# A change to a kernel

A Trainium2 kernel in Tile. Each change is traced through the code before it is run; then its result is given, and at the end why.

## The inputs

From the reference program:

~~~python
D_MODEL = 1024
BATCH = 1
SEQ = 2048
DEPTH = 1
N_MIXERS = 2
MEM_LEN = 256
GDN_HEADS = 8
GDN_HEAD_DIM = D_MODEL // GDN_HEADS
GDN_WIDTH = GDN_HEADS * GDN_HEAD_DIM
CONV_WIDTH = 4
CHUNK = 64
DIFF_HEADS = 8
DIFF_HEAD_DIM = D_MODEL // (2 * DIFF_HEADS)
DIFF_WIDTH = 2 * DIFF_HEADS * DIFF_HEAD_DIM
Q_BLOCK = 128
MEM_HEADS = 4
MEM_HEAD_DIM = 128
MEM_WIDTH = MEM_HEADS * MEM_HEAD_DIM
D_FF = 4 * D_MODEL
ALPHA = (2.0 * DEPTH) ** 0.25
BETA_INIT = (8.0 * DEPTH) ** -0.25
LN_EPS = 1e-5
RMS_EPS = 1e-6
GDN_IN = 4 * GDN_WIDTH + 2 * GDN_HEADS + MEM_WIDTH
DIFF_IN = 3 * DIFF_WIDTH + MEM_WIDTH
GDN_CAT = GDN_WIDTH + MEM_WIDTH
DIFF_CAT = DIFF_WIDTH + MEM_WIDTH
kernel_name = 'hybrid_gdn_diffattn_memxattn_deepnorm'
_drawn_inputs = setup_inputs
def setup_inputs(seed: int = 0) -> dict:
    key = jax.random.key(seed)
    ks = iter(jax.random.split(key, 40))
    nrm = lambda shape, s: jax.random.normal(next(ks), shape, jnp.float32) * s
    gain = lambda n: 1.0 + nrm((n,), 0.02)
    bias = lambda n: nrm((n,), 0.02)
    d = D_MODEL
    inp = {}
    inp['x'] = nrm((BATCH, SEQ, d), 1.0)
    inp['mem'] = nrm((BATCH, MEM_LEN, d), 1.0)
    inp['mem_ln_g'] = gain(d)
    inp['mem_ln_b'] = bias(d)
    inp['w_mem_kv'] = nrm((d, 2 * MEM_WIDTH), d ** -0.5)
    inp['l0_w_in'] = nrm((d, GDN_IN), d ** -0.5)
    inp['l0_conv_w'] = nrm((CONV_WIDTH, 3 * GDN_WIDTH), CONV_WIDTH ** -0.5)
    inp['l0_a_log'] = jnp.log(jax.random.uniform(next(ks), (GDN_HEADS,), jnp.float32, 1.0, 16.0))
    dt = jnp.exp(jax.random.uniform(next(ks), (GDN_HEADS,), jnp.float32, math.log(1e-3), math.log(1e-1)))
    inp['l0_dt_bias'] = dt + jnp.log(-jnp.expm1(-dt))
    inp['l0_gate_norm_w'] = gain(GDN_HEAD_DIM)
    inp['l0_w_out'] = nrm((GDN_CAT, d), GDN_CAT ** -0.5 * BETA_INIT)
    inp['l0_ln1_g'] = gain(d)
    inp['l0_ln1_b'] = bias(d)
    inp['l0_w_ff1'] = nrm((d, D_FF), d ** -0.5)
    inp['l0_w_ff2'] = nrm((D_FF, d), D_FF ** -0.5 * BETA_INIT)
    inp['l0_ln2_g'] = gain(d)
    inp['l0_ln2_b'] = bias(d)
    inp['l1_w_in'] = nrm((d, DIFF_IN), d ** -0.5)
    inp['l1_lambda_q1'] = nrm((DIFF_HEAD_DIM,), 0.1)
    inp['l1_lambda_k1'] = nrm((DIFF_HEAD_DIM,), 0.1)
    inp['l1_lambda_q2'] = nrm((DIFF_HEAD_DIM,), 0.1)
    inp['l1_lambda_k2'] = nrm((DIFF_HEAD_DIM,), 0.1)
    inp['l1_subln_w'] = gain(2 * DIFF_HEAD_DIM)
    inp['l1_w_out'] = nrm((DIFF_CAT, d), DIFF_CAT ** -0.5 * BETA_INIT)
    inp['l1_ln1_g'] = gain(d)
    inp['l1_ln1_b'] = bias(d)
    inp['l1_w_ff1'] = nrm((d, D_FF), d ** -0.5)
    inp['l1_w_ff2'] = nrm((D_FF, d), D_FF ** -0.5 * BETA_INIT)
    inp['l1_ln2_g'] = gain(d)
    inp['l1_ln2_b'] = bias(d)
    return inp
def setup_inputs(seed=0):
    import zlib
    import numpy as np
    out = dict(_drawn_inputs(seed))
    spreads = {}
    factors = {'mem_ln_g': 8.0,
     'mem_ln_b': 29.39,
     'l0_gate_norm_w': 26.736,
     'l0_ln1_g': 2.709,
     'l0_ln1_b': 2.8,
     'l0_ln2_g': 8.084,
     'l0_ln2_b': 8.148}
    for name, (base, spread) in spreads.items():
        noise = np.random.default_rng([zlib.crc32(name.encode()), seed]).standard_normal(out[name].shape)
        drawn = base * np.exp(spread * noise) if base else spread * noise
        out[name] = __import__('jax').numpy.asarray(drawn.astype(out[name].dtype))
    for name, factor in factors.items():
        out[name] = (out[name] * factor).astype(out[name].dtype)
    return out
~~~

## The kernel

This version passes the check below. Parts that the changes do not touch are left out, as marked.

~~~python
from contextlib import ExitStack
import concourse.bass as bass
import concourse.tile as tile
from concourse import mybir
from concourse._compat import with_exitstack
from concourse.masks import make_identity
F32 = mybir.dt.float32
F32R = mybir.dt.float32r
AF = mybir.ActivationFunctionType
ALU = mybir.AluOpType
AX = mybir.AxisListType
P = 128
TB = 512
NC = TB // P
D = 1024
KT = D // P
H = 8
MH = 4
M = 256
FF = 4096
ALPHA = 2.0 ** 0.25
LN_EPS = 1e-5
RMS_EPS = 1e-6
QO, KO, VO, ZO, AO, MO = 0, 1024, 2048, 3072, 4096, 4112
LAT = {("PE", "PE"): 0, ("DVE", "DVE"): 130, ("ACT", "ACT"): 155, ("POOL", "POOL"): 100}
LAT_FROM = {"PE": 200, "DVE": 130, "ACT": 135, "POOL": 75, "SP": 60}
MARGIN = 30
def _prod(v):
    r = 1
    for a in v:
        r *= a
    return r
class Buf:
    def __init__(self, pool, shape, dtype, tag, bufs, name):
        self.pool, self.shape, self.dtype, self.tag, self.bufs, self.name = pool, shape, dtype, tag, bufs, name
        self.ap = None
        self.psum = pool.name == "ps"
        self.users = 0
        self.end = 0
        self.held = False
        self.first = None
        self.log = []
    def get(self):
        if self.ap is None:
            self.ap = self.pool.tile(list(self.shape), self.dtype, tag=self.tag, name=self.name, bufs=self.bufs)
        return self.ap
class Ref:
    def __init__(self, buf, shape, steps=(), keys=None):
        self.buf, self.shape, self.steps, self.keys = buf, tuple(shape), steps, keys
    def _with(self, shape, *step):
        return Ref(self.buf, shape, self.steps + (step,), self.keys)
    def __getitem__(self, idx):
        ix = idx if isinstance(idx, tuple) else (idx,)
        shape = []
        for i, n in enumerate(self.shape):
            if i >= len(ix):
                shape.append(n)
            elif isinstance(ix[i], slice):
                shape.append(len(range(*ix[i].indices(n))))
        return self._with(shape, "__getitem__", (idx,), {})
    def rearrange(self, pat, **kw):
        lhs, rhs = (self._groups(x) for x in pat.split("->"))
        size = dict(kw)
        for g, n in zip(lhs, self.shape):
            known = _prod([size[a] for a in g if a in size])
            for a in g:
                if a not in size:
                    size[a] = n // known
        return self._with([_prod([size[a] for a in g]) for g in rhs], "rearrange", (pat,), kw)
    @staticmethod
    def _groups(x):
# ... lines 72 to 82 left out
        return out
    def unsqueeze(self, ax):
        return self._with(self.shape[:ax] + (1,) + self.shape[ax:], "unsqueeze", (ax,), {})
    def to_broadcast(self, shape):
        return self._with(shape, "to_broadcast", (shape,), {})
    def partition_broadcast(self, n):
        return self._with((n,) + self.shape, "partition_broadcast", (n,), {})
    def bitcast(self, dt):
        return self._with(self.shape, "bitcast", (dt,), {})
    def part(self, *keys):
        return Ref(self.buf, self.shape, self.steps, frozenset(keys))
    def get(self):
        a = self.buf.get()
        for m, args, kw in self.steps:
            a = getattr(a, m)(*args, **kw)
        return a
# ... lines 99 to 101 left out
class Recorder:
    def __init__(self, nc, tc):
        self.nc, self.tc, self.ops, self.shift = nc, tc, [], 0
        self.tags = {}
        for attr, eng in (("vector", "DVE"), ("scalar", "ACT"), ("gpsimd", "POOL"), ("tensor", "PE"), ("sync", "SP")):
            setattr(self, attr, _Engine(self, getattr(nc, attr), eng))
    def buf(self, pool, shape, dtype, tag, bufs, name):
        b = Buf(pool, shape, dtype, tag, bufs, name)
        self.tags.setdefault((pool.name, tag), []).append(b)
        return Ref(b, shape)
    def add(self, eng, fn, name, args, kw):
        o = Op()
        o.i, o.eng, o.fn, o.args, o.kw = len(self.ops), eng, fn, args, kw
# ... lines 115 to 182 left out
    def issue(self):
# ... lines 184 to 197 left out
        def ahead(b):
            v, h = order[b.key], head[b.key]
            while h < len(v) and v[h].held:
                h += 1
            head[b.key] = h
            c = 0
            while v[h] is not b:
                c += not v[h].held
                h += 1
            return c
        def place(o):
            for b in o.bufs:
                if not b.held:
                    if len(slots[b.key]) <= ahead(b):
                        wait[b.key].append(o)
                        return
                    b.held = True
                    b.since = heapq.heappop(slots[b.key])
                    again(b.key)
                o.ready = max(o.ready, b.since)
            heapq.heappush(soon[o.eng], (o.ready, o.i, o))
        def again(k):
            if wait[k]:
                w, wait[k] = sorted(set(wait[k]), key=lambda q: q.i), []
                for q in w:
                    pending.append(q)
# ... lines 224 to 272 left out
        self.total = max(o.end for o in out)
        res = lambda v: v.get() if isinstance(v, Ref) else v
        with self.tc.manual_schedule():
            for o in out:
                o.fn(*[res(a) for a in o.args], **{k: res(v) for k, v in o.kw.items()})
class _Engine:
    def __init__(self, rec, real, eng):
        self._rec, self._real, self._eng = rec, real, eng
    def __getattr__(self, name):
        fn = getattr(self._real, name)
        def call(*args, **kw):
            self._rec.add(self._eng, fn, name, args, kw)
        return call
@with_exitstack
def hybrid_layer(
    ctx: ExitStack,
    tc: tile.TileContext,
    x: bass.AP,
    xt: bass.AP,
# ... lines 292 to 307 left out
    ln2_g: bass.AP,
    ln2_b: bass.AP,
    out: bass.AP,
):
    nc = tc.nc
    S = x.shape[1]
    NB = S // TB
    xtd = xt.rearrange("(k p) s -> p k s", p=P)
    xd = x.rearrange("b (t p) d -> (b t) p d", p=P)
    od = out.rearrange("b (t p) d -> (b t) p d", p=P)
    cst = ctx.enter_context(tc.tile_pool(name="cst", bufs=1))
    wp = ctx.enter_context(tc.tile_pool(name="wp", bufs=1))
    tp = ctx.enter_context(tc.tile_pool(name="tp", bufs=1))
    sp = ctx.enter_context(tc.tile_pool(name="sp", bufs=1))
    sm = ctx.enter_context(tc.tile_pool(name="sm", bufs=1))
    ps = ctx.enter_context(tc.tile_pool(name="ps", bufs=1, space=bass.MemoryType.PSUM))
    dr = ctx.enter_context(tc.tile_pool(name="dr", bufs=2, space=bass.MemoryType.DRAM))
    NW, NR = 4, 3
    BUFS = {"d": 12, "th": 2, "s0": 8, "s1": 8, "on": 1}
    PBUFS = {"acc": 3, "ga0": 1, "ga1": 1, "pb": 2, "m": 1}
    def slot(name, tag="s0", dt=F32, shape=(P, TB)):
        return rec.buf(sp, shape, dt, tag, BUFS[tag], name)
    def small(name, shape, bufs=3, dt=F32):
        return rec.buf(sm, shape, dt, name, bufs, name)
    def bank(name, tag):
        return rec.buf(ps, (P, TB), F32, tag, PBUFS[tag], name)
    def v4(ap):
        return ap.rearrange("p (c f) -> p c f", c=NC)
    ident = cst.tile([P, P], F32, name="ident")
    make_identity(nc, ident)
    ones = cst.tile([P, P], F32, name="ones")
    nc.gpsimd.memset(ones, 1.0)
    triu = cst.tile([P, P], F32, name="triu")
    nc.gpsimd.affine_select(out=triu, in_=ones, compare_op=ALU.is_ge, fill=0.0,
                            base=0, pattern=[[1, P]], channel_multiplier=-1)
    zero = cst.tile([P, P], F32, name="zero")
    nc.gpsimd.memset(zero, 0.0)
    m_at = cst.tile([P, P], F32, name="m_at")
    nc.gpsimd.affine_select(out=m_at, in_=zero, compare_op=ALU.is_ge, fill=-1e30,
                            base=0, pattern=[[1, P]], channel_multiplier=-1)
    m_l = cst.tile([P, P], F32, name="m_l")
    nc.gpsimd.affine_select(out=m_l, in_=zero, compare_op=ALU.is_gt, fill=1e30,
                            base=0, pattern=[[-1, P]], channel_multiplier=1)
    half = cst.tile([P, 2], F32, name="half")
    nc.vector.reduce_sum(out=half, in_=ident.rearrange("p (q h i) -> p h q i", h=2, i=16),
                         axis=AX.XY)
    i16 = cst.tile([P, 16], F32, name="i16")
    nc.vector.reduce_sum(out=i16, in_=ident.rearrange("p (b i) -> p i b", i=16), axis=AX.X)
    mhalf = cst.tile([P, 4], F32, name="mhalf")
    nc.gpsimd.memset(mhalf, -0.5)
    gnw = cst.tile([P, 1], F32, name="gnw")
    nc.scalar.dma_start(out=gnw, in_=gate_norm_w.rearrange("(p o) -> p o", o=1))
    gnwh = cst.tile([P, 1], F32, name="gnwh")
    nc.vector.tensor_scalar_mul(gnwh, gnw, 0.5)
    dtb = cst.tile([P, H], F32, name="dtb")
    nc.scalar.dma_start(out=dtb, in_=dt_bias.partition_broadcast(P))
    alog = cst.tile([P, H], F32, name="alog")
    nc.scalar.dma_start(out=alog, in_=a_log.partition_broadcast(P))
    cw = cst.tile([P, 96], F32, name="cw")
    nc.scalar.dma_start(out=cw, in_=conv_w)
    rec = Recorder(nc, tc)
    BN_DIM = nc.vector.BN_STATS_DIM
    nc = rec
    state = [rec.buf(cst, (P, P), F32, "state%d" % h, 1, "state") for h in range(H)]
    for h in range(H):
        nc.gpsimd.memset(state[h], 0.0)
    nea = rec.buf(cst, (P, H), F32, "nea", 1, "nea")
    halo = rec.buf(cst, (P, 24, 3), F32, "halo", 1, "halo")
    nc.gpsimd.memset(halo, 0.0)
    NI = 1
    inv = []
    for i in range(NI):
        d = {}
        for n, f in (("XB", P), ("LB", P), ("L32", 64), ("X32", 64), ("X64", 64), ("Q", 64)):
            d[n] = rec.buf(cst, (P, NC, f), F32, n + str(i), 1, n)
            nc.gpsimd.memset(d[n], 0.0)
        inv.append(d)
    mscr = rec.buf(dr, (MH, P, 2 * M), F32, "mscr", 1, "mscr")
    def split(src, hi, lo, eng=None):
        nc.scalar.copy(out=hi, in_=src)
        (eng or nc.vector).tensor_tensor(out=lo, in0=src, in1=hi.bitcast(F32), op=ALU.subtract)
    def hilo(src, eng=None):
        hi = rec.buf(wp, (P, 1024), F32R, "whi", NW, "whi")
        lo = rec.buf(wp, (P, 1024), F32R, "wlo", NW, "wlo")
        split(src, hi, lo, eng)
        return hi, lo
    def mm3(o, lh, ll, rh, rl, start, stop):
        nc.tensor.matmul(o, lh, rh, start=start, stop=False)
        nc.tensor.matmul(o, lh, rl, start=False, stop=False)
        nc.tensor.matmul(o, ll, rh, start=False, stop=stop)
    def load_cols(w, u, eng=None):
        rt = rec.buf(wp, (P, 1024), F32, "wraw", NR, "wraw")
        nc.sync.dma_start(out=rt, in_=w[u])
        hi, lo = hilo(rt, eng)
        return hi.rearrange("p (k f) -> p k f", k=KT), lo.rearrange("p (k f) -> p k f", k=KT)
    def load_rows(w, u, nh):
        rt = rec.buf(wp, (P, 1024), F32, "wraw", NR, "wraw")
        nc.sync.dma_start(out=rt, in_=w[u, nh])
        hi, lo = hilo(rt)
        return hi.rearrange("p (k f) -> p k f", k=2), lo.rearrange("p (k f) -> p k f", k=2)
    def load_bcast(v, name):
        t = tok_tile(name)
        nc.sync.dma_start(out=t, in_=v.partition_broadcast(P))
        return t
    def layer_norm(y, g, b, dst=None):
        st = small("bn", [P, 2, BN_DIM])
        for i in range(2):
            nc.vector.bn_stats(out=st[:, i], in_=y[:, i * 512:(i + 1) * 512].part(i))
        mv = small("mv", [P, 2])
        nc.vector.bn_aggr(out=mv, in_=st)
        ve = small("ve", [P, 1])
        nc.gpsimd.tensor_scalar_add(ve, mv[:, 1:2], LN_EPS)
        rs = small("rs", [P, 1])
        nc.gpsimd.tensor_tensor(out=rs, in0=ve, in1=mhalf[:, 0:1], op=ALU.pow)
        for i in range(2):
            c = slice(i * 512, (i + 1) * 512)
            yi = y[:, c].part(i)
            nc.vector.scalar_tensor_tensor(out=yi, in0=yi, scalar=mv[:, 0:1], in1=g[:, c],
                                           op0=ALU.subtract, op1=ALU.mult)
            nc.vector.scalar_tensor_tensor(out=yi, in0=yi, scalar=rs, in1=b[:, c],
                                           op0=ALU.mult, op1=ALU.add)
            if dst is not None:
                nc.sync.dma_start(out=dst[:, c], in_=yi)
    def tok_tile(name):
        return rec.buf(tp, (P, D), F32, "tok", 8, name)
    def to_T(y, hi, lo, t):
        for j in range(2):
            pt = bank("pt", ("ga0", "ga1", "m")[(2 * t + j) % 3])
            for k in range(4):
                nc.tensor.transpose(pt[:, k * P:(k + 1) * P], y[:, (4 * j + k) * P:(4 * j + k + 1) * P].part(j), ident)
            kk = [100 * k + t for k in range(4 * j, 4 * j + 4)]
            split(v4(pt), hi[:, 4 * j:4 * j + 4, t * P:(t + 1) * P].part(*kk), lo[:, 4 * j:4 * j + 4, t * P:(t + 1) * P].part(*kk))
    def T_tiles():
        return (rec.buf(tp, (P, KT, TB), F32R, "Thi", 1, "Thi"),
                rec.buf(tp, (P, KT, TB), F32R, "Tlo", 1, "Tlo"))
    def project(o, w, T, n=TB, t0=0):
        for k in range(KT):
            kk = [100 * k + t for t in range(t0 // P, (t0 + n) // P)]
            mm3(o, w[0][:, k], w[1][:, k], T[0][:, k, t0:t0 + n].part(*kk), T[1][:, k, t0:t0 + n].part(*kk),
                k == 0, k == KT - 1)
    def memory():
        g = load_bcast(mem_ln_g, "mlg")
        b = load_bcast(mem_ln_b, "mlb")
        mh = [slot("mTh", "s0", F32R, (P, 2, M)) for _ in range(4)]
        ml = [slot("mTl", "s1", F32R, (P, 2, M)) for _ in range(4)]
        for t in range(2):
            y = tok_tile("ym")
            nc.sync.dma_start(out=y, in_=mem[0, t * P:(t + 1) * P, :])
            layer_norm(y, g, b)
            for j in range(4):
                pt = bank("pt", ("ga0", "m", "pb", "pb")[j])
                for k in range(2):
                    nc.tensor.transpose(pt[:, k * P:(k + 1) * P], y[:, (2 * j + k) * P:(2 * j + k + 1) * P], ident)
                split(pt[:, :2 * P].rearrange("p (k f) -> p k f", k=2),
                      mh[j][:, :, t * P:(t + 1) * P], ml[j][:, :, t * P:(t + 1) * P])
        for h in range(MH):
            w = load_cols(w_mem_k, h)
            a = bank("amk", "acc")
            for k in range(KT):
                mm3(a[:, :M], w[0][:, k], w[1][:, k],
                    mh[k // 2][:, k % 2], ml[k // 2][:, k % 2], k == 0, k == KT - 1)
            st = slot("mst", "th")
            nc.scalar.copy(out=st[:, :M], in_=a[:, :M])
            nc.sync.dma_start(out=mscr[h, :, :M], in_=st[:, :M])
        av = [bank("amv", "acc") for _ in range(2)]
        for kk in range(4):
            w = load_rows(w_mem_v, kk, 0)
            for m in range(2):
                for j in range(2):
                    k = kk * 2 + j
                    mm3(av[m], mh[kk][:, j, m * P:(m + 1) * P], ml[kk][:, j, m * P:(m + 1) * P],
                        w[0][:, j], w[1][:, j], k == 0, k == KT - 1)
        for m in range(2):
            st = slot("mst", "th")
            nc.scalar.copy(out=st, in_=av[m])
            nc.sync.dma_start(out=mscr[:, :, M + m * P:M + (m + 1) * P].rearrange("h p e -> p h e"),
                              in_=st.rearrange("p (h e) -> p h e", h=MH))
    def gates(b, T):
        raw = small("abraw", [P, KT, 16], 1)
        nc.sync.dma_start(out=raw, in_=w_ab.rearrange("p (k f) -> p k f", k=KT))
        w = small("abw", [P, KT, 32], 1, F32R)
        split(raw, w[:, :, :16], w[:, :, 16:])
        a = bank("aab", "acc")
        for k in range(KT):
            nc.tensor.matmul(a[:32], w[:, k], T[0][:, k].part(*range(100 * k, 100 * k + NC)), start=k == 0, stop=False)
            nc.tensor.matmul(a[:32], w[:, k], T[1][:, k].part(*range(100 * k, 100 * k + NC)), start=False, stop=k == KT - 1)
        ab = slot("ab", "th")
        nc.scalar.copy(out=ab[:32], in_=a[:32])
        pab = bank("pab", "ga0")
        for c in range(NC):
            nc.tensor.transpose(pab[:, c * 32:(c + 1) * 32], ab[:32, c * P:(c + 1) * P], ident[:32, :32])
        pc = pab[:, :P].rearrange("p (c f) -> p f c", c=NC)
        pv = small("gab", [P, 16, NC], 1)
        nc.vector.tensor_copy(pv, pc[:, 16:])
        nc.vector.tensor_tensor(out=pv, in0=pc[:, :16], in1=pv, op=ALU.add)
        sh = [P, H, NC]
        if b == 0:
            ea = small("ea", [P, H], 1)
            nc.scalar.activation(ea, alog, AF.Exp)
            nc.vector.tensor_scalar_mul(nea, ea, -1.0)
        y = small("gy", sh, 1)
        nc.vector.tensor_tensor(out=y, in0=pv[:, 0:H], in1=dtb.unsqueeze(2).to_broadcast(sh), op=ALU.add)
        eb = small("geb", sh, 1)
        nc.scalar.activation(eb, pv[:, H:2 * H], AF.Exp, scale=-1.0)
        t = small("gt", sh, 1)
        nc.vector.scalar_tensor_tensor(out=t, in0=y, scalar=-1.0, in1=y, op0=ALU.mult, op1=ALU.max)
        e = small("ge", sh, 1)
        nc.scalar.activation(e, t, AF.Exp, scale=-1.0)
        d = small("gd", sh, 1)
        nc.vector.tensor_scalar_add(d, e, 2.0)
        nc.vector.reciprocal(d, d)
        s = small("gs", sh, 1)
        nc.vector.tensor_tensor(out=s, in0=e, in1=d, op=ALU.mult)
        z = small("gz", sh, 1)
        nc.vector.tensor_tensor(out=z, in0=s, in1=s, op=ALU.mult)
        p = small("gp", sh, 1)
        nc.vector.tensor_scalar_mul(p, z, 1.0 / 17.0)
        for q in (15.0, 13.0, 11.0, 9.0, 7.0, 5.0, 3.0):
            nc.vector.scalar_tensor_tensor(out=p, in0=p, scalar=1.0 / q, in1=z, op0=ALU.add, op1=ALU.mult)
        nc.vector.scalar_tensor_tensor(out=p, in0=p, scalar=1.0, in1=s, op0=ALU.add, op1=ALU.mult)
        r = small("gr", sh, 1)
        nc.vector.tensor_scalar_max(r, y, 0.0)
        nc.vector.scalar_tensor_tensor(out=p, in0=p, scalar=2.0, in1=r, op0=ALU.mult, op1=ALU.add)
        g = small("gg", sh, 1)
        nc.vector.tensor_tensor(out=g, in0=p, in1=nea.unsqueeze(2).to_broadcast(sh), op=ALU.mult)
        pg = bank("pg", "ga0")
        gf = g.rearrange("p h c -> p (h c)")
        nc.tensor.matmul(pg[:, 0:32], triu, gf, start=True, stop=True)
        nc.tensor.matmul(pg[:, 32:64], ones, gf, start=True, stop=True)
        G = {}
        gc = G["gc"] = small("gc", sh, 2)
        gcf = gc.rearrange("p h c -> p (h c)")
        nc.vector.tensor_copy(gcf, pg[:, 0:32])
        G["ngc"] = small("ngc", sh, 2)
        nc.vector.tensor_scalar_mul(G["ngc"], gc, -1.0)
        kd = small("gkd", sh, 1)
        nc.vector.tensor_tensor(out=kd.rearrange("p h c -> p (h c)"), in0=pg[:, 32:64], in1=gcf, op=ALU.subtract)
        G["ekd"] = small("ekd", sh, 2)
        nc.scalar.activation(G["ekd"], kd, AF.Exp)
        G["el"] = small("el", sh, 2)
        nc.scalar.activation(G["el"].rearrange("p h c -> p (h c)"), pg[:, 32:64], AF.Exp)
        eg = small("eg", sh, 1)
        nc.scalar.activation(eg, gc, AF.Exp)
        G["neg"] = small("neg", sh, 2)
        nc.vector.tensor_scalar_mul(G["neg"], eg, -1.0)
        nc.vector.tensor_scalar_add(eb, eb, 1.0)
        G["beta"] = small("beta", sh, 2)
        nc.vector.reciprocal(G["beta"], eb)
        G["betah"] = small("betah", sh, 2)
        nc.vector.tensor_scalar_mul(G["betah"], G["beta"], 0.5)
        pt = bank("pgt", "ga0")
        nc.tensor.transpose(pt[:32, :P], gcf, ident)
        gct = small("gct", [32, P], 2)
        nc.vector.tensor_copy(gct, pt[:32, :P])
        scr = rec.buf(dr, (32, P), F32, "scr", 2, "scr")
        nc.sync.dma_start(out=scr, in_=gct)
        G["scr"] = scr
        return G
    def dense(b, h, T, G, w0=None):
        res = {}
        for nm, o in (("q", QO), ("k", KO), ("v", VO), ("z", ZO)):
            w = w0 if w0 and nm == "q" else load_cols(w_in, o // P + h, nc.gpsimd)
            a = bank("a" + nm, "acc")
            project(a, w, T)
            c = slot("c" + nm, "d")
            th = slot("th", "th")
            if nm == "z":
                nc.scalar.activation(th, a, AF.Tanh, scale=0.5)
                nc.vector.scalar_tensor_tensor(out=c, in0=th, scalar=1.0, in1=a, op0=ALU.add, op1=ALU.mult)
            else:
                gi = o // P + h
                raw = rec.buf(tp, (P, TB + 3), F32, "raw", 2, "raw")
                nc.scalar.copy(out=raw[:, 3:], in_=a)
                nc.gpsimd.tensor_copy(raw[:, 0:3], halo[:, gi].part(gi))
                if b < NB - 1:
                    nc.gpsimd.tensor_copy(halo[:, gi].part(gi), raw[:, TB:TB + 3])
                nc.scalar.activation(c, a, AF.Copy, scale=cw[:, 72 + gi:73 + gi])
                for j in range(3):
                    nc.vector.scalar_tensor_tensor(out=c, in0=raw[:, j:j + TB], scalar=cw[:, j * 24 + gi:j * 24 + gi + 1],
                                                   in1=c, op0=ALU.mult, op1=ALU.add)
                nc.scalar.activation(th, c, AF.Tanh, scale=0.5)
                nc.vector.scalar_tensor_tensor(out=c, in0=th, scalar=1.0, in1=c, op0=ALU.add, op1=ALU.mult)
            res[nm] = c
        par = "ga%d" % (h % 2)
        ss = small("ss", [P, 2 * NC])
        kd = res["kd"] = slot("kd", "s%d" % (h % 2))
        for n, nm in enumerate("kq"):
            pt = bank("pt" + nm, par)
            for c in range(NC):
                nc.tensor.transpose(pt[:, c * P:(c + 1) * P], res[nm][:, c * P:(c + 1) * P], ident)
            for c in range(NC):
                j = small("j" + nm, [P, P], 1)
                nc.scalar.activation(j, pt[:, c * P:(c + 1) * P], AF.Square,
                                     accum_out=ss[:, n * NC + c:n * NC + c + 1])
            if nm == "k":
                for c in range(NC):
                    nc.scalar.activation(kd[:, c * P:(c + 1) * P], pt[:, c * P:(c + 1) * P], AF.Copy,
                                         scale=G["ekd"][:, h, c:c + 1])
        nc.gpsimd.tensor_scalar_add(ss, ss, 4 * RMS_EPS)
        rk = small("rk", [P, NC])
        nc.gpsimd.tensor_tensor(out=rk, in0=ss[:, :NC], in1=mhalf, op=ALU.pow)
        res["e4"] = small("e4", [P, NC], 4)
        nc.gpsimd.tensor_scalar_mul(res["e4"], ss[:, NC:], P * RMS_EPS)
        res["vbs"] = small("vbs", [P, NC])
        nc.gpsimd.tensor_tensor(out=res["vbs"], in0=G["betah"][:, h], in1=rk, op=ALU.mult)
        bh = res["bh"] = small("bh", [P, NC])
        nc.gpsimd.tensor_tensor(out=bh, in0=G["beta"][:, h], in1=rk, op=ALU.mult)
        nc.gpsimd.tensor_tensor(out=bh, in0=bh, in1=rk, op=ALU.mult)
        res["nbe"] = small("nbe", [P, NC], 4)
        nc.gpsimd.tensor_tensor(out=res["nbe"], in0=bh, in1=G["neg"][:, h], op=ALU.mult)
        return res
    def invert(L, par):
        Lq = small("Lq", [P, 32, NC], 2)
        for q in range(4):
            r = slice(32 * q, 32 * q + 32)
            nc.vector.tensor_copy(Lq[r].rearrange("p f c -> p c f"), L[r, :, 32 * q:32 * q + 32])
            nc.gpsimd.tensor_copy(inv[par % NI]["LB"][r, :, 32 * q:32 * q + 16], L[r, :, 32 * q:32 * q + 16])
        for p in range(2):
            nc.gpsimd.tensor_copy(inv[par % NI]["L32"][64 * p + 32:64 * p + 64, :, 32 * p:32 * p + 32],
                                  L[64 * p + 32:64 * p + 64, :, 64 * p:64 * p + 32])
        Lc = small("Lc", [P, 16, NC], 2)
        nc.vector.tensor_scalar_mul(Lc, Lq[:, 0:16], half[:, 0:1])
        nc.vector.scalar_tensor_tensor(out=Lc, in0=Lq[:, 16:32], scalar=half[:, 1:2], in1=Lc,
                                       op0=ALU.mult, op1=ALU.add)
        Xc = small("Xc", [P, 16, NC], 2)
        nc.vector.tensor_copy(Xc, i16.unsqueeze(2).to_broadcast([P, 16, NC]))
        B = small("Bc", [P, 16, NC], 2)
        for j in range(15):
            w = j + 1
            nc.vector.stream_shuffle(B[:, :w], Xc[:, :w], [j] * 16 + [16 + j] * 16)
            nc.vector.tensor_tensor(out=B[:, :w], in0=B[:, :w],
                                    in1=Lc[:, j:j + 1].to_broadcast([P, w, NC]), op=ALU.mult)
            nc.vector.tensor_tensor(out=Xc[:, :w], in0=Xc[:, :w], in1=B[:, :w], op=ALU.subtract)
        Z = small("Z32", [P, NC, 32], 2)
# ... lines 642 to 644 left out
        ZT = small("ZT32", [P, NC, 32], 2)
        nc.vector.transpose(ZT.rearrange("p c f -> p (c f)"), Z.rearrange("p c f -> p (c f)"))
        XB, LB, L32, X32, X64, Q = (inv[par % NI][n] for n in ("XB", "LB", "L32", "X32", "X64", "Q"))
        Y = slot("Y", "s%d" % par)
# ... lines 649 to 653 left out
        W = P - 16
# ... lines 655 to 657 left out
        nc.scalar.copy(out=Q[:W, :, :16], in_=pq)
# ... lines 659 to 662 left out
        Z = small("Z32", [P, NC, 32], 2)
# ... lines 664 to 666 left out
        for r in quads:
            nc.scalar.copy(out=Y3[r, :, r], in_=ZT[r])
        pq = bank("pq", "ga%d" % par)[:64, :P].rearrange("p (c f) -> p c f", c=NC)
        for c in range(NC):
            nc.tensor.matmul(pq[:, c], L32[:, c], ZT[:, c], start=True, stop=True)
        nc.scalar.copy(out=Q[:64, :, :32], in_=pq)
        pp = bank("pp", "ga%d" % par)[:64, :P].rearrange("p (c f) -> p c f", c=NC)
        for c in range(NC):
            nc.tensor.matmul(pp[:, c], X32[:, c], Q[:, c, :32], start=True, stop=True)
        for p in range(2):
            nc.vector.tensor_scalar_mul(Y3[64 * p:64 * p + 32, :, 64 * p + 32:64 * p + 64],
                                        pp[32 * p:32 * p + 32], -1.0)
        pq = bank("pq", "ga%d" % par)[:64, :2 * P].rearrange("p (c f) -> p c f", c=NC)
        for c in range(NC):
            nc.tensor.matmul(pq[:, c], L[:, c, :64], Y3[:, c, 64:], start=True, stop=True)
        px = bank("px", "ga%d" % par)[:64, :2 * P].rearrange("p (c f) -> p c f", c=NC)
        for c in range(NC):
            nc.tensor.transpose(px[:, c], Y3[:64, c, :64], ident[:64, :64])
        nc.vector.tensor_copy(X64[:64], px)
        nc.scalar.copy(out=Q[:64], in_=pq)
        pp = bank("pp", "ga%d" % par)[:64, :2 * P].rearrange("p (c f) -> p c f", c=NC)
        for c in range(NC):
            nc.tensor.matmul(pp[:, c], X64[:, c], Q[:, c], start=True, stop=True)
        nc.vector.tensor_scalar_mul(Y3[:64, :, 64:], pp, -1.0)
        return Y3
    def sumsq(p3, nm):
        o = small(nm, [P, NC])
        for c in range(NC):
            j = small("j" + nm, [P, P], 1)
            nc.scalar.activation(j, p3[:, c], AF.Square, accum_out=o[:, c:c + 1])
        return o
    def gdn_a(h, r, G):
        par = h % 2
        q, k, v, z = (r[n] for n in "qkvz")
        q3, k3, v3 = v4(q), v4(k), v4(v)
        sc = lambda n, c: G[n][:, h, c:c + 1]
        gb = slot("gb", "s%d" % par)
        nc.sync.dma_start(out=gb, in_=G["scr"][4 * h:4 * h + 4].rearrange("c i -> (c i)").partition_broadcast(P))
        gb3 = v4(gb)
        def trans(a3, nm):
            pt = bank(nm, "ga%d" % par)
            for c in range(NC):
                nc.tensor.transpose(pt[:, c * P:(c + 1) * P], a3[:, c], ident)
            return v4(pt)
        kd3 = v4(r["kd"])
        bh, vbs = r["bh"], r["vbs"]
        dl = slot("dl", "s%d" % par)
        dl3 = v4(dl)
        nc.vector.tensor_tensor(out=dl3, in0=gb3, in1=m_l.unsqueeze(1).to_broadcast([P, NC, P]), op=ALU.add)
        for c in range(NC):
            nc.scalar.activation(dl3[:, c], dl3[:, c], AF.Exp, bias=sc("gc", c), scale=-1.0)
        pkk = bank("pkk", "ga%d" % par)
        for c in range(NC):
            nc.tensor.matmul(pkk[:, c * P:(c + 1) * P], k3[:, c], k3[:, c], start=True, stop=True)
        for c in range(NC):
            nc.vector.scalar_tensor_tensor(out=dl3[:, c], in0=v4(pkk)[:, c], scalar=bh[:, c:c + 1], in1=dl3[:, c],
                                           op0=ALU.mult, op1=ALU.mult)
        Y3 = invert(dl3, par)
        pv = trans(v3, "ptv")
        vb = slot("vb", "s%d" % par)
        vb3 = v4(vb)
        for c in range(NC):
            nc.scalar.activation(vb3[:, c], pv[:, c], AF.Copy, scale=vbs[:, c:c + 1])
        at = slot("at", "s%d" % par)
        at3 = v4(at)
        nc.gpsimd.tensor_tensor(out=at3, in0=gb3, in1=m_at.unsqueeze(1).to_broadcast([P, NC, P]), op=ALU.add)
        for c in range(NC):
            nc.scalar.activation(at3[:, c], at3[:, c], AF.Exp, bias=sc("ngc", c))
        pa = bank("pqk", "ga%d" % par)
        for c in range(NC):
            nc.tensor.matmul(pa[:, c * P:(c + 1) * P], k3[:, c], q3[:, c], start=True, stop=True)
        nc.vector.tensor_tensor(out=at, in0=pa, in1=at, op=ALU.mult)
        qd = slot("qd", "s%d" % par)
        nc.scalar.activation(qd, gb, AF.Exp)
        nc.vector.tensor_tensor(out=qd, in0=qd, in1=q, op=ALU.mult)
        qd3 = v4(qd)
        return dict(k3=k3, z=z, kd3=kd3, vb3=vb3, at3=at3, qd3=qd3, Y3=Y3, nbe=r["nbe"], e4=r["e4"])
    def gdn_b(h, A, G, cat):
        k3, z, kd3, vb3, at3, qd3, Y3, nbe, e4 = (
            A[n] for n in ("k3", "z", "kd3", "vb3", "at3", "qd3", "Y3", "nbe", "e4"))
        sc = lambda n, c: G[n][:, h, c:c + 1]
        Sh = state[h]
        po = v4(bank("po", "pb"))
        for c in range(NC):
            pc = bank("pc", "pb")
            nc.tensor.matmul(pc[:, 0:P], k3[:, c], Sh, start=True, stop=True)
            nc.tensor.matmul(po[:, c], qd3[:, c], Sh, start=True, stop=False)
            R = small("R", [P, P], 2)
            nc.vector.scalar_tensor_tensor(out=R, in0=pc[:, 0:P], scalar=nbe[:, c:c + 1], in1=vb3[:, c],
                                           op0=ALU.mult, op1=ALU.add)
            nc.tensor.matmul(pc[:, P:2 * P], Y3[:, c], R, start=True, stop=True)
            vt = small("vt", [P, P], 2)
            nc.scalar.copy(out=vt, in_=pc[:, P:2 * P])
            nc.tensor.matmul(pc[:, 2 * P:3 * P], kd3[:, c], vt, start=True, stop=True)
            nc.tensor.matmul(po[:, c], at3[:, c], vt, start=False, stop=True)
            nc.vector.scalar_tensor_tensor(out=Sh, in0=Sh, scalar=sc("el", c), in1=pc[:, 2 * P:3 * P],
                                           op0=ALU.mult, op1=ALU.add)
        oss = sumsq(po, "oss")
        m4 = small("m4", [P, NC])
        nc.gpsimd.tensor_scalar_mul(m4, oss, 1.0 / P)
        nc.gpsimd.tensor_tensor(out=m4, in0=m4, in1=e4, op=ALU.add)
        ro = small("ro", [P, NC])
        nc.gpsimd.tensor_tensor(out=ro, in0=m4, in1=mhalf, op=ALU.pow)
        on = slot("on", "on")
        on3 = v4(on)
        for c in range(NC):
            nc.scalar.activation(on3[:, c], po[:, c], AF.Copy, scale=ro[:, c:c + 1])
        pt = bank("pto", "pb")
        for c in range(NC):
            nc.tensor.transpose(pt[:, c * P:(c + 1) * P], on3[:, c], ident)
        nc.vector.scalar_tensor_tensor(out=cat, in0=pt, scalar=gnwh, in1=z, op0=ALU.mult, op1=ALU.mult)
    def mem_proj(h, T):
        w = load_cols(w_in, 4 * H + h)
        a = bank("amq", "acc")
        project(a, w, T)
        t = tok_tile("mq")
        mq, mkv = t[:, :TB].part(0), t[:, TB:].part(1)
        nc.scalar.copy(out=mq, in_=a)
        nc.sync.dma_start(out=mkv, in_=mscr[h])
        return mq, mkv
    def mem_attn(h, mq, mkv, cat):
        scale = P ** -0.5
        t = tok_tile("pr")
        pr = [t[:, j * TB:(j + 1) * TB].rearrange("p (t m) -> p t m", t=2).part(j) for j in range(2)]
        for j in range(2):
            sps = bank("sps", MB).rearrange("p (t m) -> p t m", t=2)
            for t in range(2):
                c = 2 * j + t
                nc.tensor.matmul(sps[:, t], mq[:, c * P:(c + 1) * P], mkv[:, :M], start=True, stop=True)
            mx = small("mx", [P, 2])
            nc.vector.reduce_max(out=mx, in_=sps, axis=AX.X)
            nm = small("nmx", [P, 2])
            nc.vector.tensor_scalar_mul(nm, mx, -scale)
            su = small("su", [P, 2])
            for t in range(2):
                nc.scalar.activation(pr[j][:, t], sps[:, t], AF.Exp, bias=nm[:, t:t + 1], scale=scale,
                                     accum_out=su[:, t:t + 1])
            rc = small("rc", [P, 2])
            nc.vector.reciprocal(rc, su)
            for t in range(2):
                nc.vector.tensor_scalar_mul(pr[j][:, t], pr[j][:, t], rc[:, t:t + 1])
        t = tok_tile("pm")
        pm = [t[:, m * TB:(m + 1) * TB].part(m) for m in range(2)]
        for m in range(2):
            pT = bank("pmT", MB)
            for c in range(NC):
                nc.tensor.transpose(pT[:, c * P:(c + 1) * P], pr[c // 2][:, c % 2, m * P:(m + 1) * P], ident)
            nc.scalar.copy(out=pm[m], in_=pT)
        po = bank("pmo", MB)
        for m in range(2):
            nc.tensor.matmul(po, mkv[:, M + m * P:M + (m + 1) * P], pm[m], start=m == 0, stop=m == 1)
        nc.vector.tensor_copy(cat, po)
    MB = "m"
    MEM_AT = {6: 0, 7: 1, 8: 2, 9: 3}
    BT = (("ga0", "ga1", "m", "acc"), ("pb", "pb", "ga0", "ga1"))
    for b in range(NB):
        T = T_tiles()
        for j in range(KT // 2):
            xj = tok_tile("xj").rearrange("p (k f) -> p k f", k=2)
            nc.sync.dma_start(out=xj, in_=xtd[:, 2 * j:2 * j + 2, b * TB:(b + 1) * TB])
            kk = [100 * (2 * j + i) + t for t in range(NC) for i in range(2)]
            split(xj, T[0][:, 2 * j:2 * j + 2].part(*kk), T[1][:, 2 * j:2 * j + 2].part(*kk))
            if j == 0:
                w0 = load_cols(w_in, 0, nc.gpsimd)
        G = gates(b, T)
        catt = [None] * 6
        cat = [None] * 12
        def cat_slot(i):
            if catt[i // 2] is None:
                catt[i // 2] = tok_tile("cat")
            cat[i] = catt[i // 2][:, (i % 2) * TB:(i % 2 + 1) * TB].part(i % 2)
        for i in range(12):
            cat_slot(i)
# ... lines 840 to 853 left out
        def out_proj(k0, tail=None):
            ch = [slot("ch", "d", F32R) for _ in range(4)]
            cl = [slot("cl", "s%d" % (k0 // 4 % 2), F32R) for _ in range(4)]
            for k in range(4):
                split(cat[k0 + k], ch[k], cl[k])
            first = ys[0] is None
            if first:
                for t in range(NC):
                    ys[t] = tok_tile("y")
                    nc.sync.dma_start(out=ys[t], in_=xd[b * NC + t])
            ws = {}
            def part(t, nh, tag):
                a = bank("ao", tag)
                for u in range(2):
                    if (u, nh) not in ws:
                        ws[u, nh] = load_rows(w_out, k0 // 2 + u, nh)
                    for j in range(2):
                        k = 2 * u + j
                        mm3(a, ch[k][:, t * P:(t + 1) * P], cl[k][:, t * P:(t + 1) * P],
                            ws[u, nh][0][:, j], ws[u, nh][1][:, j], k == 0, k == 3)
                yh = ys[t][:, nh * 512:(nh + 1) * 512].part(nh)
                nc.vector.scalar_tensor_tensor(out=yh, in0=yh, scalar=ALPHA if first else 1.0, in1=a,
                                               op0=ALU.mult, op1=ALU.add)
# ... lines 877 to 890 left out
        def norm1(t):
            layer_norm(ys[t], g1, b1)
            to_T(ys[t], T1[0], T1[1], t)
# ... lines 894 to 896 left out
        NG = FF // 512
        for g in range(NG):
# ... lines 899 to 913 left out
            ws = {}
            def part(t, nh, a, us):
                for u in us:
                    if (u, nh) not in ws:
                        ws[u, nh] = load_rows(w_ff2, g * 2 + u, nh)
                    for j in range(2):
                        k = 2 * u + j
                        mm3(a, hh[k][:, t * P:(t + 1) * P], hl[k][:, t * P:(t + 1) * P],
                            ws[u, nh][0][:, j], ws[u, nh][1][:, j], k == 0, k == 3)
            def add(t, nh, a):
                yh = ys[t][:, nh * 512:(nh + 1) * 512].part(nh)
                nc.vector.scalar_tensor_tensor(out=yh, in0=yh, scalar=ALPHA if g == 0 else 1.0, in1=a,
                                               op0=ALU.mult, op1=ALU.add)
            if g < NG - 1:
                for nh in range(2):
                    aa = [bank("af2", BT[nh][t]) for t in range(NC)]
                    for u in range(2):
                        for t in range(NC):
                            part(t, nh, aa[t], (u,))
                    for t in range(NC):
                        add(t, nh, aa[t])
            else:
                for t in range(NC):
                    for nh in range(2):
                        a = bank("af2", BT[nh][t])
                        part(t, nh, a, (0, 1))
                        add(t, nh, a)
                    layer_norm(ys[t], g2, b2, od[b * NC + t])
    rec.issue()
def layouts(i):
    import numpy as np
    def cols(w):
        return w.reshape(KT, P, -1, P).transpose(2, 1, 0, 3).reshape(-1, P, KT * P)
    def rows(w):
        return w.reshape(-1, 2, P, w.shape[1] // 512, 512).transpose(0, 3, 2, 1, 4).reshape(-1, w.shape[1] // 512, P, 1024)
    i = {k: np.asarray(v) for k, v in i.items()}
    w = i["l0_w_in"]
    d = {
# ... lines 952 to 955 left out
        "mem_ln_b": i["mem_ln_b"],
        "w_mem_k": cols(i["w_mem_kv"][:, :MH * P]),
        "w_mem_v": rows(i["w_mem_kv"][:, MH * P:]),
        "w_in": cols(np.concatenate([w[:, :AO], w[:, MO:]], axis=1)),
        "w_ab": w[:, AO:MO].reshape(KT, P, 16).transpose(1, 0, 2).reshape(P, KT * 16),
# ... lines 961 to 966 left out
        "ln1_b": i["l0_ln1_b"],
        "w_ff1": cols(i["l0_w_ff1"]),
        "w_ff2": rows(i["l0_w_ff2"]),
        "ln2_g": i["l0_ln2_g"],
        "ln2_b": i["l0_ln2_b"],
    }
    return {k: np.ascontiguousarray(v) for k, v in d.items()}
def kernel(**inputs):
    import concourse.bacc as _bacc
    import concourse.tile as _tile
    from concourse import mybir as _mybir
    from concourse.bass_utils import run_bass_kernel_spmd as _run
    nc = _bacc.Bacc("TRN2", target_bir_lowering=False, num_devices=1)
    arrays, args = {}, []
    for name, a in layouts(inputs).items():
        arrays[f"in_{name}_dram"] = a
        args.append(nc.dram_tensor(f"in_{name}_dram", a.shape, _mybir.dt.from_np(a.dtype), kind="ExternalInput").ap())
    args.append(nc.dram_tensor("out_0_dram", arrays["in_x_dram"].shape, _mybir.dt.float32, kind="ExternalOutput").ap())
    with _tile.TileContext(nc, schedule_with_timeline_sim=True) as tc:
        hybrid_layer(tc, *args)
    r = _run(nc, [arrays], core_ids=[0])
    return r.results[0]["out_0_dram"]
~~~

## The check

Each version is built for the chip and then run in the instruction-level simulator with its race detector on. The run must end, and the outputs must be finite and agree with the reference within bounds. A version can fail by a data race, a semaphore race, a deadlock, NaN or inf, wrong values, a read of memory that it has not written, or a refusal by the build. The simulator fills memory that was never written with NaN and refuses most reads of bytes that still belong to an earlier tile. Tile gives a tile its slot at its first write; tiles of one tag take their slots in the order in which the code first writes them, while other ready work may be reordered; a deadlock over slots is found when the kernel is built.

## Change 1, to the kernel above

~~~diff
--- before.py
+++ after.py
@@ -382,7 +382,7 @@
             d[n] = rec.buf(cst, (P, NC, f), F32, n + str(i), 1, n)
             nc.gpsimd.memset(d[n], 0.0)
         inv.append(d)
-    mscr = rec.buf(dr, (MH, P, 2 * M), F32, "mscr", 1, "mscr")
+    mscr = rec.buf(dr, (MH, P, 2, 2 * M), F32R, "mscr", 1, "mscr")
     def split(src, hi, lo, eng=None):
         nc.scalar.copy(out=hi, in_=src)
         (eng or nc.vector).tensor_tensor(out=lo, in0=src, in1=hi.bitcast(F32), op=ALU.subtract)
@@ -466,9 +466,9 @@
             for k in range(KT):
                 mm3(a[:, :M], w[0][:, k], w[1][:, k],
                     mh[k // 2][:, k % 2], ml[k // 2][:, k % 2], k == 0, k == KT - 1)
-            st = slot("mst", "th")
-            nc.scalar.copy(out=st[:, :M], in_=a[:, :M])
-            nc.sync.dma_start(out=mscr[h, :, :M], in_=st[:, :M])
+            st = slot("mst", "d", F32R).rearrange("p (u m) -> p u m", u=2)
+            split(a[:, :M], st[:, 0], st[:, 1])
+            nc.sync.dma_start(out=mscr[h, :, :, :M], in_=st)
         av = [bank("amv", "acc") for _ in range(2)]
         for kk in range(4):
             w = load_rows(w_mem_v, kk, 0)
@@ -478,10 +478,11 @@
                     mm3(av[m], mh[kk][:, j, m * P:(m + 1) * P], ml[kk][:, j, m * P:(m + 1) * P],
                         w[0][:, j], w[1][:, j], k == 0, k == KT - 1)
         for m in range(2):
-            st = slot("mst", "th")
-            nc.scalar.copy(out=st, in_=av[m])
-            nc.sync.dma_start(out=mscr[:, :, M + m * P:M + (m + 1) * P].rearrange("h p e -> p h e"),
-                              in_=st.rearrange("p (h e) -> p h e", h=MH))
+            st = [slot("mst", "d", F32R) for _ in range(2)]
+            split(av[m], st[0], st[1])
+            for u in range(2):
+                nc.sync.dma_start(out=mscr[:, :, u, M + m * P:M + (m + 1) * P].rearrange("h p e -> p h e"),
+                                  in_=st[u].rearrange("p (h e) -> p h e", h=MH))
     def gates(b, T):
         raw = small("abraw", [P, KT, 16], 1)
         nc.sync.dma_start(out=raw, in_=w_ab.rearrange("p (k f) -> p k f", k=KT))
@@ -779,9 +780,9 @@
         w = load_cols(w_in, 4 * H + h)
         a = bank("amq", "acc")
         project(a, w, T)
-        t = tok_tile("mq")
-        mq, mkv = t[:, :TB].part(0), t[:, TB:].part(1)
-        nc.scalar.copy(out=mq, in_=a)
+        mq = [rec.buf(tp, (P, TB), F32R, "mq", 4, "mq") for _ in range(2)]
+        split(a, mq[0], mq[1])
+        mkv = rec.buf(tp, (P, 2, 2 * M), F32R, "mkv", 2, "mkv")
         nc.sync.dma_start(out=mkv, in_=mscr[h])
         return mq, mkv
     def mem_attn(h, mq, mkv, cat):
@@ -792,7 +793,8 @@
             sps = bank("sps", MB).rearrange("p (t m) -> p t m", t=2)
             for t in range(2):
                 c = 2 * j + t
-                nc.tensor.matmul(sps[:, t], mq[:, c * P:(c + 1) * P], mkv[:, :M], start=True, stop=True)
+                mm3(sps[:, t], mq[0][:, c * P:(c + 1) * P], mq[1][:, c * P:(c + 1) * P], mkv[:, 0, :M], mkv[:, 1, :M],
+                    True, True)
             mx = small("mx", [P, 2])
             nc.vector.reduce_max(out=mx, in_=sps, axis=AX.X)
             nm = small("nmx", [P, 2])
@@ -805,16 +807,16 @@
             nc.vector.reciprocal(rc, su)
             for t in range(2):
                 nc.vector.tensor_scalar_mul(pr[j][:, t], pr[j][:, t], rc[:, t:t + 1])
-        t = tok_tile("pm")
-        pm = [t[:, m * TB:(m + 1) * TB].part(m) for m in range(2)]
+        pm = [[rec.buf(tp, (P, TB), F32R, "pm", 4, "pm") for _ in range(2)] for m in range(2)]
         for m in range(2):
             pT = bank("pmT", MB)
             for c in range(NC):
                 nc.tensor.transpose(pT[:, c * P:(c + 1) * P], pr[c // 2][:, c % 2, m * P:(m + 1) * P], ident)
-            nc.scalar.copy(out=pm[m], in_=pT)
+            split(pT, pm[m][0], pm[m][1])
         po = bank("pmo", MB)
         for m in range(2):
-            nc.tensor.matmul(po, mkv[:, M + m * P:M + (m + 1) * P], pm[m], start=m == 0, stop=m == 1)
+            e = slice(M + m * P, M + (m + 1) * P)
+            mm3(po, mkv[:, 0, e], mkv[:, 1, e], pm[m][0], pm[m][1], m == 0, m == 1)
         nc.vector.tensor_copy(cat, po)
     MB = "m"
     MEM_AT = {6: 0, 7: 1, 8: 2, 9: 3}
@@ -982,7 +984,7 @@
         arrays[f"in_{name}_dram"] = a
         args.append(nc.dram_tensor(f"in_{name}_dram", a.shape, _mybir.dt.from_np(a.dtype), kind="ExternalInput").ap())
     args.append(nc.dram_tensor("out_0_dram", arrays["in_x_dram"].shape, _mybir.dt.float32, kind="ExternalOutput").ap())
-    with _tile.TileContext(nc, schedule_with_timeline_sim=True) as tc:
+    with _tile.TileContext(nc, auto_bufs=True) as tc:
         hybrid_layer(tc, *args)
     r = _run(nc, [arrays], core_ids=[0])
     return r.results[0]["out_0_dram"]
~~~

### Trace

**Step 1. The diff, hunk by hunk.**
- Hunk 1: `mscr` (DRAM pool `dr`, one buffer) goes from (MH, P, 2*M) F32 to (MH, P, 2, 2*M) F32R.
- Hunk 2: in `memory`, the key store takes one slot of tag `d` as F32R, viewed "p (u m)" with u=2. `split` fills it from bank `acc`, then one DMA stores it.
- Hunk 3: the value store takes two F32R `d` slots per m, one `split`, two DMAs.
- Hunk 4: `mem_proj` drops a `tok` tile. It adds tag `mq` (4 bufs, P×512 F32R) and tag `mkv` (2 bufs, P×2×512 F32R) in pool `tp`.
- Hunk 5: the `sps` matmul becomes `mm3` on bank `m`.
- Hunk 6: `pm` leaves `tok` for a new tag `pm` (4 bufs, P×512 F32R); `split(pT, ...)` and `mm3(po, ...)` follow.
- Hunk 7: the TileContext option `schedule_with_timeline_sim=True` becomes `auto_bufs=True`.

**Step 2. Shapes of the scratch traffic.** Keys: the slot holds 512 elements, so `st` is (128, 2, 256); `mscr[h, :, :, :M]` is (128, 2, 256). `a[:, :M]` is 256 wide, as is `st[:, 0]`. Values at m=0: `mscr[:, :, u, 256:384]` is (4, 128, 128), rearranged to (128, 4, 128), and `st[u]` as "p (h e)" is (128, 4, 128). At m=1 the columns are 384:512. The reload `mscr[h]` is (128, 2, 512), equal to `mkv`. For every h, both u planes get columns 0:256 from the key loop and 256:512 from the value loop, so each byte of `mscr` has a writer. The shapes agree.

**Step 3. Does the score product keep its meaning?** `mm3` issues hi·hi with start=True, then hi·lo and lo·hi with start=False, the last with stop=True. For t=0 it covers columns 0:256 of bank `m`, for t=1 columns 256:512. The second start clears the written bits of the whole bank, as the Trainium skill's PSUM page says. By code order the three t=0 matmuls precede it, and that page adds that matmuls start and complete in program order. Bits are cleared, not data, so the t=0 sums stay. How `issue` and `add` order operations on one buffer is left out. Neither Ref carries part keys, so the printed lines give no sign of the two groups being separated. Nothing here points to a fault.

**Step 4. The second product.** For m=0, start=True on hi·hi and stop=False at the end; for m=1, start=False and stop=True on the last. That is six matmuls into `po`, one clearing start. Operands are `mkv[:, u, e]` (128×128; `e` is 256:384 at m=0 and 384:512 at m=1) against `pm[m][u]` (128×512), all F32R as in the weight products. The output is 512 fp32, exactly one bank.

**Step 5. Operands of the new splits.** `nc.scalar.copy` reads PSUM and writes SBUF. The vector subtract has one PSUM input (`pT`, `a` or `av[m]`) and one SBUF input (`hi.bitcast(F32)`). One PSUM tensor input is within the VectorE limit, and GpSimd is not used here. `st[:, 0]` is written before the subtract reads it. These close.

**Step 6. Is each new DMA legal on its queue?** The stores are `nc.sync.dma_start(out=mscr[h, :, :, :M], in_=st)` and the loop over u; the load is `nc.sync.dma_start(out=mkv, in_=mscr[h])`. In all three both sides are now F32R. Before, `mscr`, `st` and the `tok` tile were F32.

The Trainium skill's DMA page says that a float32r source is read as float32, so a float32r destination always counts as a cast. It lists a cast during DMA as available only from GpSimd's software descriptors, a restriction enforced at build time. `sync` is the hardware path. At h=0 of `memory` the first store has a float32r source and a float32r destination, so it is a cast on the sync queue. No `bitcast(F32)` stands on either side. The other printed sync loads go to `wraw`, `abraw`, `tok`, `gb`, all F32, so no printed DMA already relies on an F32R destination. The same condition holds for all the value stores and for the `mkv` reload. The suspicion follows through to a refusal when the instruction is built.

**Step 7. Does SBUF still hold the pools?** The new tags add mq 4×2048 = 8192, mkv 2×4096 = 8192 and pm 4×2048 = 8192, together 24576 bytes per partition. The `tok` tag stays at 8 buffers, so nothing is returned.

Totals before the change, from printed declarations:
- `wp`: 12288 + 16384 + 16384 = 45056.
- `tp`: 32768 + 16384 + 16384 + about 4160 = 69696.
- `sp`: 24576 + 4096 + 16384 + 16384 + 2048 = 63488.
- `cst`: about 16320.
- `sm`: about 16160.

The sum is about 210720, against the roughly 208 KiB (212992) that the Trainium skill's SBUF page gives as usable. With 24576 more it is about 235296, beyond even 224 KiB (229376). The left-out kernel lines could only add tags.

**Step 8. Could `auto_bufs=True` relieve that?** Every tile is requested with an explicit `bufs=self.bufs`. What the option does to such requests is not stated, so whether it shrinks them is open. The Recorder's printed `place` counts its own slots, so a silent reduction could also disturb its order. The space finding is therefore likely rather than certain. Step 6 does not depend on it, since the option changes no dtype.

**Step 9. Slots in `memory`.** The stores use four `d` slots for keys and four for values, eight of twelve, each with a DMA as its last reader. `th` loses these users. No cycle shows in that phase.

**Step 10. Weighing.** The arithmetic, shapes and accumulation flags hold together. Two findings remain, and both belong to the build. The float32r-to-float32r transfers on `nc.sync` are met on every schedule, when the first `mscr` store is created; the 24576 added bytes overrun SBUF unless the new option shrinks the pools. No wrong value or race would be reached first. The forecast is a refusal by the build, most likely over the cast on the hardware DMA queue, with the space overrun behind it.

Verdict before the run: the build refuses it (chance of passing: 10 in 100).

### Result

The version was refused by the build.

~~~text
ValueError: only gpsimd can initiate dmas that cast (dtypes that differ, or float32r to float32r), but attempted to cast in_=AP(tensor=Tile(name='mst_638', shape=VecI64([128, 512]), dtype=dt.float32r, base_partition=0, manual_sbuf_range=None, manual_base_name=None, donated_from=None), offset=0, ap=[[512, 128], [256, 2], [1, 256]], const_val=None, runtime_checks=(), dep_tracking_offset=None) to out=AP(tensor=Tile(name='mscr_652', shape=VecI64([4, 128, 2, 512]), dtype=dt.float32r, base_partition=0, manual_sbuf_range=None, manual_base_name=None, donated_from=None), offset=0, ap=[[1024, 128], [512, 2], [1, 256]], const_val=None, runtime_checks=(), dep_tracking_offset=None)
  line 988, in kernel: hybrid_layer(tc, *args)
  line 944, in hybrid_layer: rec.issue()
  line 277, in issue: o.fn(*[res(a) for a in o.args], **{k: res(v) for k, v in o.kw.items()})
~~~

## Trying a fix

Step 6 found this fault. The message's `in_` is `mst_638`, the [128, 2, 256] view of the key slot; its `out` is `mscr_652`, [4, 128, 2, 512] at h=0. Both are float32r on `nc.sync`. The value stores and the `mkv` load repeat it, so all three move to `nc.gpsimd`.

~~~diff
--- before.py
+++ after.py
@@ -469,5 +469,5 @@
             st = slot("mst", "d", F32R).rearrange("p (u m) -> p u m", u=2)
             split(a[:, :M], st[:, 0], st[:, 1])
-            nc.sync.dma_start(out=mscr[h, :, :, :M], in_=st)
+            nc.gpsimd.dma_start(out=mscr[h, :, :, :M], in_=st)
         av = [bank("amv", "acc") for _ in range(2)]
         for kk in range(4):
@@ -482,5 +482,5 @@
             split(av[m], st[0], st[1])
             for u in range(2):
-                nc.sync.dma_start(out=mscr[:, :, u, M + m * P:M + (m + 1) * P].rearrange("h p e -> p h e"),
+                nc.gpsimd.dma_start(out=mscr[:, :, u, M + m * P:M + (m + 1) * P].rearrange("h p e -> p h e"),
                                   in_=st[u].rearrange("p (h e) -> p h e", h=MH))
     def gates(b, T):
@@ -784,5 +784,5 @@
         split(a, mq[0], mq[1])
         mkv = rec.buf(tp, (P, 2, 2 * M), F32R, "mkv", 2, "mkv")
-        nc.sync.dma_start(out=mkv, in_=mscr[h])
+        nc.gpsimd.dma_start(out=mkv, in_=mscr[h])
         return mq, mkv
     def mem_attn(h, mq, mkv, cat):
~~~

The build names GpSimd as the engine that may start such a cast, and the values are already float32r, so the transfers should keep them. Two risks remain: the left-out Recorder lines may not cost a `dma_start` on POOL, and the 24576 bytes of `mq`, `mkv` and `pm` likely overrun SBUF unless `auto_bufs=True` shrinks something. The second weighs more, so a further refusal is more likely than a pass. Chance of passing: 27 in 100.

The patched version was refused by the build.

~~~text
PeakLoopError: pack FATAL on SB (fail_noalt): failing tile XB0_cst_56 (2048B), peak=185248, live_at_fail=185248, shortfall=2048B — no free window for the failing tile and no placed tile left to move out of its way: the committed schedule keeps more bytes live together than the packer could lay out
  line 987, in kernel: with _tile.TileContext(nc, auto_bufs=True) as tc:
~~~

### A second try, on top of the first

The first fault is gone: the build passes the casts and stops at the space that step 7 suspected. The message comes from `auto_bufs=True` in line 987: its packer finds no window for `XB0_cst_56`, 2048 bytes (NC*P*4), with 185248 live. Hunk 7 brought that packer in place of the setting under which the kernel passed, so that line goes back. Fixed slots then need room: `mq`, `mkv` and `pm` add 8192 each, 24576, to about 210720. `mq` and each `pm` pair fill one 4096-byte `tok` tile, and `mkv` keeps one 4096-byte buffer, loaded in `mem_attn`, paid for by one `wraw` buffer. `mq` no longer shares a tile with `mkv`, so it dies after the scores: `pr` and two `pm` tiles then make three, as `mq`, `pr` and `pm` did before.

~~~diff
--- before.py
+++ after.py
@@ -323,5 +323,5 @@
     ps = ctx.enter_context(tc.tile_pool(name="ps", bufs=1, space=bass.MemoryType.PSUM))
     dr = ctx.enter_context(tc.tile_pool(name="dr", bufs=2, space=bass.MemoryType.DRAM))
-    NW, NR = 4, 3
+    NW, NR = 4, 2
     BUFS = {"d": 12, "th": 2, "s0": 8, "s1": 8, "on": 1}
     PBUFS = {"acc": 3, "ga0": 1, "ga1": 1, "pb": 2, "m": 1}
@@ -781,10 +781,11 @@
         a = bank("amq", "acc")
         project(a, w, T)
-        mq = [rec.buf(tp, (P, TB), F32R, "mq", 4, "mq") for _ in range(2)]
+        t = rec.buf(tp, (P, D), F32R, "tok", 8, "mq")
+        mq = [t[:, u * TB:(u + 1) * TB].part(u) for u in range(2)]
         split(a, mq[0], mq[1])
-        mkv = rec.buf(tp, (P, 2, 2 * M), F32R, "mkv", 2, "mkv")
-        nc.gpsimd.dma_start(out=mkv, in_=mscr[h])
+        mkv = rec.buf(tp, (P, 2, 2 * M), F32R, "mkv", 1, "mkv")
         return mq, mkv
     def mem_attn(h, mq, mkv, cat):
+        nc.gpsimd.dma_start(out=mkv, in_=mscr[h])
         scale = P ** -0.5
         t = tok_tile("pr")
@@ -808,5 +809,6 @@
             for t in range(2):
                 nc.vector.tensor_scalar_mul(pr[j][:, t], pr[j][:, t], rc[:, t:t + 1])
-        pm = [[rec.buf(tp, (P, TB), F32R, "pm", 4, "pm") for _ in range(2)] for m in range(2)]
+        pt = [rec.buf(tp, (P, D), F32R, "tok", 8, "pm") for _ in range(2)]
+        pm = [[pt[m][:, u * TB:(u + 1) * TB].part(u) for u in range(2)] for m in range(2)]
         for m in range(2):
             pT = bank("pmT", MB)
@@ -985,5 +987,5 @@
         args.append(nc.dram_tensor(f"in_{name}_dram", a.shape, _mybir.dt.from_np(a.dtype), kind="ExternalInput").ap())
     args.append(nc.dram_tensor("out_0_dram", arrays["in_x_dram"].shape, _mybir.dt.float32, kind="ExternalOutput").ap())
-    with _tile.TileContext(nc, auto_bufs=True) as tc:
+    with _tile.TileContext(nc, schedule_with_timeline_sim=True) as tc:
         hybrid_layer(tc, *args)
     r = _run(nc, [arrays], core_ids=[0])
~~~

By the printed sizes the total returns to that of the passing kernel: 4096 more for `mkv`, 4096 less for `wraw`. In code order no more `tok` tiles are live than before, and each `wraw` buffer dies at its split, so two should do. What stays open is a slot deadlock through a left-out caller, and the values, which no run has reached. Both look less likely than a pass. Chance of passing: 68 in 100.

The patched version passed the check.

The run confirms the patch as a whole; no hunk was tested alone, and it was not run on a chip. It cures both refusals for the check. It gives up `auto_bufs=True`, one `wraw` buffer, one of the two `mkv` buffers, and the separate `mq` and `pm` buffers, whose tiles now come from `tok`. The second refusal ends with that option taken back; whether its packer could lay out the patched tiles was not tried. "The space that step 7 suspected" is inexact: step 7 summed fixed slots, while the packer counts bytes live together.

## Why change 1 failed

Two rules decide it. The first is stated by the message: a float32r destination counts as a cast even from a float32r source, and only gpsimd may start a casting DMA. Before the change `mscr`, the `mst` slots and the `tok` tile that held `mkv` were F32, so their transfers on `nc.sync` were plain copies.

The second came to light once the casts were accepted. Under `auto_bufs=True` the build must find each tile a free window among the tiles live with it, and a total of live bytes below the usable SBUF does not promise that. Without that option, pools that are open together, as all are here, need room for every tag's buffers times its size, unless tiles are placed with `offset=`. The old kernel met this by keeping `mq` with `mkv`, and the `pm` halves, in `tok` tiles.

On a chip. The build refuses this version, so no program exists and nothing reaches a chip.

The trace in hindsight. Step 6 decided the first refusal, with the right cause and the right first instruction.

Step 8 is false in "Every tile is requested with an explicit `bufs=self.bufs`": fourteen constants, such as `cst.tile([P, P], F32, name="ident")`, pass no `bufs`; only the Recorder's buffers do.

Step 7's sum recounts to 210720, and 235296 with the new tags. Neither is what the first try met: with `auto_bufs=True` the packer failed at 185248 live bytes, below the 212992 of step 7, for want of a window. The patched version, without that option, brings the sum back to 210720. No run tried 235296 in fixed slots.

Step 3 left order to lines of `issue` and `add` that are not printed.

To carry over. When a change turns a staging or scratch buffer into float32r, check every DMA that touches it: a float32r destination is a cast even from a float32r source, so only gpsimd may start it. Then recount the space that the new tags take, since the first refusal can hide a second.
